# A change to a kernel

A Trainium2 kernel in raw Bass. Each change is traced through the code before it is run; then its result is given, and at the end why.

## The inputs

From the reference program:

~~~python
D_MODEL = 1024
BATCH = 1
SEQ = 512
DEPTH = 2
GRID_W = 64
CTX_LEN = 256
EPS = 1e-6
F32 = jnp.float32
N_EVEN = (DEPTH + 1) // 2
N_ODD = DEPTH // 2
DA_HEADS = 4
DA_QK_DIM = 64
DA_V_DIM = 2 * DA_QK_DIM
DA_SCALE = DA_QK_DIM ** -0.5
DA_QBLOCK = 128
ROPE_THETA = 10000.0
ROPE_PAIRS = DA_QK_DIM // 4
DA_QW = DA_HEADS * 2 * DA_QK_DIM
DA_VW = DA_HEADS * DA_V_DIM
DA_IN = 2 * DA_QW + DA_VW
GDN_HEADS = 4
GDN_DK = 128
GDN_DV = 128
GDN_CONV = 4
GDN_CHUNK = 64
GDN_W = GDN_HEADS * GDN_DK
GDN_VW = GDN_HEADS * GDN_DV
GDN_IN = 2 * GDN_W + 2 * GDN_VW + 4 * GDN_HEADS
L0_IN = DA_IN + GDN_IN
MIX0_OUT = DA_VW + GDN_VW
LRU_WIDTH = D_MODEL
LRU_BLOCKS = 8
LRU_BW = LRU_WIDTH // LRU_BLOCKS
LRU_CONV = 4
LRU_C = 8.0
FFN_HIDDEN = int(math.ceil(8 * D_MODEL / 3 / 256)) * 256
kernel_name = "hybrid_diffattn_gdn_rglru_prefix_dit"
~~~

The reference program's inputs, by name, type and shape:

~~~text
x: float32 [1, 512, 1024]
c: float32 [1, 1024]
ctx: float32 [1, 256, 1024]
c_ctx: float32 [1024]
ev_norm1: float32 [1, 1024]
ev_norm2: float32 [1, 1024]
ev_ada_w: float32 [1, 1024, 6144]
ev_ada_b: float32 [1, 6144]
ev_w_in: float32 [1, 1024, 3600]
ev_w_out: float32 [1, 1024, 1024]
ev_q_norm: float32 [1, 64]
ev_k_norm: float32 [1, 64]
ev_lam_q1: float32 [1, 64]
ev_lam_k1: float32 [1, 64]
ev_lam_q2: float32 [1, 64]
ev_lam_k2: float32 [1, 64]
ev_sub_norm: float32 [1, 128]
ev_gdn_conv: float32 [1, 4, 1536]
ev_gdn_a_log: float32 [1, 2, 4]
ev_gdn_dt_bias: float32 [1, 2, 4]
ev_gdn_o_norm: float32 [1, 128]
ev_ffn_w_gu: float32 [1, 1024, 5632]
ev_ffn_w_down: float32 [1, 2816, 1024]
od_norm1: float32 [1, 1024]
od_norm2: float32 [1, 1024]
od_ada_w: float32 [1, 1024, 6144]
od_ada_b: float32 [1, 6144]
od_w_in: float32 [1, 1024, 2048]
od_conv_w: float32 [1, 4, 1024]
od_conv_b: float32 [1, 1024]
od_w_r: float32 [1, 2, 8, 128, 128]
od_b_r: float32 [1, 2, 1024]
od_w_i: float32 [1, 2, 8, 128, 128]
od_b_i: float32 [1, 2, 1024]
od_lam: float32 [1, 2, 1024]
od_w_out: float32 [1, 1024, 1024]
od_ffn_w_gu: float32 [1, 1024, 5632]
od_ffn_w_down: float32 [1, 2816, 1024]
~~~

## The kernel

This version passes the check below. Parts that the changes do not touch are left out, as marked.

~~~python
import concourse.bass as bass
from concourse import mybir
import numpy as np
P = 128
D = 1024
KD = D // P
CT, LT = 256, 512
T = CT + LT
TC = T // 2
NTT = T // P
NCT = CT // P
CP, LP, TP = 2, 2 + CT + 2, 774
PADDED = TP - 4
F = 2816
KH = F // 2 // P
H = 4
EPS = 1e-6
LAMBDA_INIT = 0.2
GRID_W = 64
NU0 = 28
SCOLS = 16
def shape_constants():
# ... lines 23 to 44 left out
class Gemm:
    def __init__(self, name, n, k, kind, segs, after, flush=False):
        self.name, self.n, self.k, self.kind, self.segs, self.flush = name, n, k, kind, segs, flush
        self.act_out = {"both": n, "dve": 0, "act": n, "turns": n // 2}[kind]
        self.dve_out = {"both": n, "dve": n, "act": 0, "turns": n // 2}[kind]
        self.pend = None if after is None or after.flush else after.last_group
        self.last_group = segs[-1][2]
        self.ub = after.ub + after.n if after else 0
        self.ea = after.ea + after.act_out if after else 6
        self.ed = after.ed + after.dve_out if after else 6
def build(nc, A, out, stop=99, dump=None):
    f32, f32r = mybir.dt.float32, mybir.dt.float32r
    ALU, ACT, AX = mybir.AluOpType, mybir.ActivationFunctionType, mybir.AxisListType
    ds = bass.ds
    BASE = (nc.sbuf_base + 31) // 32 * 32
    place = [BASE]
    def at(off, name, shape, dt=f32):
        return nc.alloc_sbuf_tensor_at(name, [P] + list(shape), dt, offset=off)
    def region(nbytes):
        off = place[0]
        place[0] += (nbytes + 31) // 32 * 32
        return off
    R_X = region(4 * KD * T)
    R_Y = region(8 * KD * T)
    R_U = region(4 * NU0 * TP)
    R_W = region(4 * 2 * KH * P)
    R_S = region(8 * 2 * KH * P)
    R_A = region(4 * 2 * KD * P)
    X = at(R_X, "X", [KD, T])
    YH = at(R_Y, "YH", [KD, T], f32r)
    YL = at(R_Y + 4 * KD * T, "YL", [KD, T], f32r)
    U = at(R_U, "U", [NU0, TP])
    WRAW = at(R_W, "WRAW", [2, KH * P])
    WHI = at(R_S, "WHI", [2, KH * P], f32r)
    WLO = at(R_S + 4 * 2 * KH * P, "WLO", [2, KH * P], f32r)
    ARAW = at(R_A, "ARAW", [2, D])
    def small(name, shape, dt=f32):
        n = 4
        for s in shape:
            n *= s
        return at(region(n), name, shape, dt)
    CST = small("CST", [3, P])
    IDENT, ONES, HEADS = CST[:, 0, :], CST[:, 1, :], CST[:, 2, :]
    VT = small("VT", [3, P])
    SC = small("SC", [2 * KD])
    MOD = [small(f"MOD{l}", [48, 2]) for l in range(2)]
    AN = small("AN", [2, KD, 2])
    R_C = region(8 * D)
    ACC = at(R_C, "ACC", [2, D])
    EPSC = small("EPSC", [1])
    RS = at(R_U + 79872, "RS", [T])
    SQA = at(R_U + 82944, "SQA", [T])
    WSR = at(R_U + 82944, "WSR", [KD, SCOLS])
    WSH = at(R_U + 83456, "WSH", [KD, SCOLS], f32r)
    WSL = at(R_U + 83968, "WSL", [KD, SCOLS], f32r)
    SG = small("SG", [NTT, SCOLS])
    assert place[0] <= 229368, place[0]
    XTOK = at(R_U, "XTOK", [NTT, D])
    VR = at(R_U + 4 * NTT * D, "VR", [3, P])
    CR = at(R_U + 4 * NTT * D + 4 * 3 * P, "CR", [P])
    AFIRST = [at(R_Y, "AFIRST0", [6, 2 * D]), at(R_U + 28672, "AFIRST1", [2, 2 * D])]
    SQ = at(R_U + 67584, "SQ", [2, T])
    TMP = at(R_U + 67584 + 8 * T, "TMP", [2, T])
    VK = at(R_Y, "VK", [NTT, H * P])
    PR = at(R_Y + 12288, "PR", [2, 2, T])
    WT = at(R_Y + 24576, "WT", [2, T])
    ROPE = at(R_Y + 30720, "ROPE", [2, LT])
    HSQ = at(R_Y + 34816, "HSQ", [2, PADDED])
    HRS = at(R_Y + 40992, "HRS", [2, PADDED])
    GN = at(R_C, "GN", [16])
    AST = at(R_C + 64, "AST", [24, 8])
    LAM = at(R_C + 832, "LAM", [8])
    OA = at(R_U + 4 * 8 * TP, "OA", [H, T])
    CV = at(R_Y, "CV", [2, PADDED])
    KTOK = at(R_U, "KTOK", [NTT, H, P])
    VTOK = at(R_U + 12288, "VTOK", [NTT, H, P])
    OG = at(R_U + 4 * 20 * TP, "OG", [H, T])
# ... lines 122 to 125 left out
    TRI = at(R_Y + 40960, "TRI", [16, P])
    small_at = [R_C + 1024]
    def gdn_small(name):
        small_at[0] += 192
        return at(small_at[0] - 192, name, [6, 8])
    BETA, GX, GE, GZ, GZ2, GP, GG, GC, GL, EG, EGL, DEC, BEG = [gdn_small(n) for n in (
        "BETA", "GX", "GE", "GZ", "GZ2", "GP", "GG", "GC", "GL", "EG", "EGL", "DEC", "BEG")]
    ALDT = at(R_C + 1024 + 13 * 192, "ALDT", [2, 8])
    EAL = at(R_C + 1024 + 13 * 192 + 64, "EAL", [8])
    OSQ = at(R_U, "OSQ", [2, T])
    ORS = at(R_U + 8 * T, "ORS", [2, T])
    OT = at(R_U + 16 * T, "OT", [2, T])
    OGAIN = at(R_C + 4096, "OGAIN", [2])
    HH = at(R_U, "HH", [KH, T], f32r)
    HL = at(R_U + 4 * KH * T, "HL", [KH, T], f32r)
    SILU = at(R_U + 67584, "SILU", [T])
    HF = at(R_U + 67584 + 4 * T, "HF", [T])
    UG = at(R_U, "UG", [KD, LT])
    XR = at(R_U + 16384, "XR", [KD, TP])
    XC = at(R_U + 41152, "XC", [KD, TP])
    WG = at(R_U + 65920, "WG", [2, 2, KD, P])
    LB = [[at(off + 6176 * b, f"L{n}{b}", [2, PADDED]) for b, n in enumerate("RIA")]
          for off in (R_Y, R_Y + 18528, R_U + 16384)]
    LH = [at(R_Y + 37056, "LH0", [2, PADDED]), at(R_U + 16384 + 18528, "LH1", [2, PADDED])]
    LS = [at(R_C + 64 * b, f"LS{b}", [16]) for b in range(7)]
    OUTT = at(R_U, "OUTT", [LT // P, D])
    G = [nc.alloc_psum_tensor(f"G{s}", [P, 2, 512], f32) for s in range(2)]
    N = nc.alloc_psum_tensor("N", [P, 2, 512], f32)
    MA = nc.alloc_psum_tensor("MA", [P, 2, 512], f32)
    M, ADA = MA[:, 0, :], MA[:, 1, :]
    BANKS = [G[0][:, 0, :], G[0][:, 1, :], G[1][:, 0, :], G[1][:, 1, :]]
    WIN0 = Gemm("win0", NU0, KD, "both", [(0, 4, 2), (4, 8, 3), (8, 12, 4), (12, 14, None)], None)
# ... lines 158 to 169 left out
    GEMMS = [WIN0, WOUT0, GU0A, DN0A, GU0B, DN0B, WIN1X, WIN1G, WOUT1, GU1A, DN1A, GU1B, DN1B]
    sem = nc.alloc_semaphore
    cst_in, vec_in, x_in, ws_in = sem("cst_in"), sem("vec_in"), sem("x_in"), sem("ws_in")
    vr_zero, small_set = sem("vr_zero"), sem("small_set")
    vec_t, vt_set, sc_set = sem("vec_t"), sem("vt_set"), sem("sc_set")
    x_t = sem("x_t")
    raw_full = [sem("raw_full0"), sem("raw_full1")]
    hi_split, lo_split, mm_done = sem("hi_split"), sem("lo_split"), sem("mm_done")
    evac_act, evac_dve = sem("evac_act"), sem("evac_dve")
    ada_full = [sem("ada_full0"), sem("ada_full1")]
    ada_first = [sem(f"ada_first{b}") for b in range(4)]
    c_in, c_t, sqa_set = sem("c_in"), sem("c_t"), sem("sqa_set")
    ada_used, ada_red, mod_set, gain_set = sem("ada_used"), sem("ada_red"), sem("mod_set"), sem("gain_set")
    sq_done, sq_mm, rs_done, tmp_done, yh_done, yl_done = (
        sem("sq_done"), sem("sq_mm"), sem("rs_done"), sem("tmp_done"), sem("yh_done"), sem("yl_done"))
    ws_split, sg_mm, sg_set = sem("ws_split"), sem("sg_mm"), sem("sg_set")
    dump_in = sem("dump_in")
    rope_in, mask_in, ald_in = sem("rope_in"), sem("mask_in"), sem("ald_in")
    gn_set, lam_prod, lam_mm, lam_exp, lam_set = sem("gn_set"), sem("lam_prod"), sem("lam_mm"), sem("lam_exp"), sem("lam_set")
    hsq_done, hsq_mm, hln_done, hrs_done, hn_done = sem("hsq_done"), sem("hsq_mm"), sem("hln_done"), sem("hrs_done"), sem("hn_done")
    rope_sw, rope_cos, rope_done = sem("rope_sw"), sem("rope_cos"), sem("rope_done")
# ... lines 191 to 235 left out
    NVEC = len(rows) + len(halves)
    V0, V1, V2 = VT[:, 0, :], VT[:, 1, :], VT[:, 2, :]
    def wtile(w, k0, kn, col, n=P):
        return w[k0 * P:(k0 + kn) * P, :].rearrange("(k p) c -> p k c", p=P)[:, :, ds(col, n)]
    def sp_unit(sp, g, i, s, src):
        if not (isinstance(i, int) and g.ub + 2 * i + s < 2):
            sp.wait_ge(lo_split, g.ub + 2 * i + s - 1)
        sp.dma_start(WRAW[:, s, 0:g.k * P].rearrange("p (k c) -> p k c", c=P), src).then_inc(raw_full[s], 16)
    def act_hi(act, g, i, s):
        act.wait_ge(raw_full[s], 16 * (g.ub // 2 + i + 1))
        if not (isinstance(i, int) and g.ub + 2 * i + s < 2):
            act.wait_ge(mm_done, g.ub + 2 * i + s - 1)
        nc.scalar.activation(WHI[:, s, 0:g.k * P], WRAW[:, s, 0:g.k * P], ACT.Copy).then_inc(hi_split, 1)
    def act_stream(act, g, out, started=False, then=None):
        if not started:
            for s in range(2):
# ... lines 252 to 257 left out
        for s in range(2):
            if then:
                act_hi(act, then, 0, s)
            if out:
                out(g.n // 2 - 1, s)
    def sp_stream(sp, g, src, started=False):
        for i0, i1, gi in g.segs:
            def pair(i):
                for s in range(2):
                    if not (started and isinstance(i, int) and i == 0):
                        sp_unit(sp, g, i, s, src(i, s))
                    if gi is not None:
                        sp_ada(sp, gi, i - i0, s)
            first = i0
            if i0 == 0 or gi == 2:
                pair(i0)
                first = i0 + 1
            with sp.Fori(first, i1) as i:
                pair(i)
    def pe_stream(pe, g, chunks, hi, lo, ready):
        def product(i, s):
            return pe_products(s, g.k, chunks, hi, lo, ready if isinstance(i, int) and i == 0 and s == 0 else None)
        pe.wait_ge(evac_act, g.ea)
        pe.wait_ge(evac_dve, g.ed)
        def unit(i, s):
            pe.wait_ge(lo_split, g.ub + 2 * i + s + 1)
            if not (isinstance(i, int) and i == 0):
                if g.kind in ("both", "act"):
                    pe.wait_ge(evac_act, g.ea + 2 * i + s - 1)
                if g.kind in ("both", "dve"):
                    pe.wait_ge(evac_dve, g.ed + 2 * i + s - 1)
                if g.kind == "turns":
                    pe.wait_ge(evac_dve if s else evac_act, (g.ed if s else g.ea) + i)
            product(i, s).then_inc(mm_done, 1)
        pend = g.pend
        for i0, i1, gi in g.segs:
            unit(i0, 0)
            if pend is not None:
                pe_ada_sum(pe, pend)
            unit(i0, 1)
            with pe.Fori(i0 + 1, i1) as i:
                for s in range(2):
                    unit(i, s)
            pend = gi
        if g.flush and pend is not None:
            pe_ada_sum(pe, pend)
    def dve_stream(dve, g, out):
        pend = g.pend
        for i0, i1, gi in g.segs:
            for s in range(2):
                out(i0, s)
                if gi is not None:
                    dve_ada(dve, gi, 0, s)
                if pend is not None:
                    dve_mod(dve, pend)
                    pend = None
            with dve.Fori(i0 + 1, i1) as i:
                for s in range(2):
                    out(i, s)
                    if gi is not None:
                        dve_ada(dve, gi, i - i0, s)
            pend = gi
        if g.flush and pend is not None:
            dve_mod(dve, pend)
    def pool_lo(pool, g, norm=None):
        def low(i, s):
            pool.wait_ge(hi_split, g.ub + 2 * i + s + 1)
            nc.gpsimd.tensor_tensor(WLO[:, s, 0:g.k * P], WRAW[:, s, 0:g.k * P],
                                    WHI[:, s, 0:g.k * P].bitcast(f32), ALU.subtract).then_inc(lo_split, 1)
        def add(i, s):
            t0 = segs(norm)[0][0]
            u = 2 * i + s
            pool.wait_ge(sq_done, KD * norm + u + 1)
            pool.wait_ge(sqa_set, (KD + 1) * (norm - 1) + u + 1)
            nc.gpsimd.tensor_tensor(SQA[:, t0:T], SQA[:, t0:T], SQ[:, s, t0:T], ALU.add).then_inc(sqa_set, 1)
        if norm is None:
            with pool.Fori(0, g.n // 2) as i:
# ... lines 335 to 343 left out
        if norm == 3:
            pool.wait_ge(ug_set, KD)
        nc.gpsimd.memset(SQA[:], 0.0).then_inc(sqa_set, 1)
        with pool.Fori(1, g.n // 2) as i:
            for s in range(2):
# ... lines 349 to 352 left out
    def act_squares(act, g, norm):
        t0 = segs(norm)[0][0]
        def out(i, s):
            u = 2 * i + s
            act.wait_ge(evac_dve, g.ed + u + 1)
            act.wait_ge(sqa_set, (KD + 1) * (norm - 1) + u)
            nc.scalar.activation(SQ[:, s:s + 1, t0:T], X[:, ds(u, 1), t0:T], ACT.Square).then_inc(sq_done, 1)
        return out
    def pe_products(s, kn, chunks, hi, lo, ready=None):
        for k in range(kn):
            if ready:
                ready(k)
            wh, wl = WHI[:, s, k * P:(k + 1) * P], WLO[:, s, k * P:(k + 1) * P]
            for c, (t0, n) in enumerate(chunks):
                o = G[s][:, c, 0:n]
                nc.tensor.matmul(o, wl, hi[:, k, t0:t0 + n], start=k == 0, stop=False)
                nc.tensor.matmul(o, wh, lo[:, k, t0:t0 + n], start=False, stop=False)
                last = nc.tensor.matmul(o, wh, hi[:, k, t0:t0 + n], start=False, stop=k == kn - 1)
        return last
    PADS = [(0, CP), (CP + CT, LP), (LP + LT, TP)]
    pads_set = sem("pads_set")
    BOTH = [(0, TC), (TC, TC)]
    def slab(gi, k):
        w = A["ev_ada_w" if gi < 6 else "od_ada_w"][0]
        return w.rearrange("(k p) c -> p k c", p=P)[:, ds(k, 1), D * (gi % 6):D * (gi % 6 + 1)]
    def first_slab(k):
        return AFIRST[0][:, k, :] if k < 6 else AFIRST[1][:, k - 6, :]
    def sp_ada(sp, gi, j, s):
        r = 8 * (gi - 2) + 2 * j + s
        if not (isinstance(j, int) and r < 2):
            sp.wait_ge(ada_used, r - 1)
        sp.dma_start(ARAW[:, s:s + 1, :], slab(gi, 2 * j + s)).then_inc(ada_full[s], 16)
    def dve_ada(dve, gi, j, s):
        dve.wait_ge(ada_full[s], 16 * (4 * (gi - 2) + j + 1))
        if isinstance(j, int) and j == 0 and s == 0:
            dve.wait_ge(ada_red, gi)
        else:
            dve.wait_ge(ada_used, 8 * (gi - 2) + 2 * j + s)
        for c in range(2):
            if isinstance(j, int) and j == 0 and s == 0:
                last = nc.vector.tensor_scalar(ACC[:, c, :], ARAW[:, s, :], SC[:, c:c + 1], None, ALU.mult)
            else:
                last = nc.vector.scalar_tensor_tensor(ACC[:, c:c + 1, :], ARAW[:, s:s + 1, :], SC[:, ds(2 * (2 * j + s) + c, 1)],
                                                      ACC[:, c:c + 1, :], ALU.mult, ALU.add)
        last.then_inc(ada_used, 1)
    def pe_ada_sum(pe, gi):
        pe.wait_ge(ada_used, 8 * (gi - 1))
        for f in range(KD):
            for c in range(2):
                o = ADA[:, 16 * gi + 2 * f + c:16 * gi + 2 * f + c + 1]
                last = nc.tensor.matmul(o, ACC[:, c, f * P:(f + 1) * P], ONES[:, 0:1], start=True, stop=True)
        last.then_inc(ada_red, 1)
    def dve_mod(dve, gi):
        dve.wait_ge(ada_red, max(gi + 1, 2))
        l, v = gi // 6, gi % 6
        return nc.vector.tensor_tensor(
            MOD[l][:, 8 * v:8 * v + 8, :], ADA[:, 16 * gi:16 * gi + 16].rearrange("p (u c) -> p u c", c=2),
            V0[:, 32 + 48 * l + 8 * v:40 + 48 * l + 8 * v].unsqueeze(2).broadcast_to([P, KD, 2]), ALU.add).then_inc(mod_set, 1)
    def segs(n):
        return [(CT, T, 0)] if n == 3 else [(0, CT, 1), (CT, T, 0)]
    def nchunks(n):
        return [(CT, LT)] if n == 3 else BOTH
    def act_norm(act, n, between=None):
        t0 = segs(n)[0][0]
        chunks = nchunks(n)
# ... lines 418 to 424 left out
        for c, (a, m) in enumerate(chunks):
            nc.scalar.activation(RS[:, a:a + m], N[:, c, 0:m], ACT.Ln, bias=EPSC[:, 0:1], scale=1.0 / D).then_inc(rs_done, 1)
        act.wait_ge(rs_done, 3 * n + len(chunks))
        nc.scalar.activation(RS[:, t0:T], RS[:, t0:T], ACT.Exp, scale=-0.5).then_inc(rs_done, 1)
        if between:
            between()
# ... lines 431 to 436 left out
    def pe_norm_first(pe, k):
        pe.wait_ge(sq_done, k + 1)
        for c, (a, m) in enumerate(BOTH):
            last = nc.tensor.matmul(N[:, c, 0:m], ONES, SQ[:, k % 2, a:a + m], start=k == 0, stop=k == KD - 1)
        last.then_inc(sq_mm, 1)
    def pe_norm(pe, n):
        pe.wait_ge(sqa_set, (KD + 1) * n)
        for c, (a, m) in enumerate(nchunks(n)):
            last = nc.tensor.matmul(N[:, c, 0:m], ONES, SQA[:, a:a + m], start=True, stop=True)
        last.then_inc(sq_mm, 1)
    def ready_norm(pe, n):
        return lambda k: pe.wait_ge(yl_done, KD * n + k + 1)
    def dve_norm(dve, n):
        dve.wait_ge(rs_done, 3 * n + len(nchunks(n)) + 1)
        def scaled(k):
            if k >= 2:
                dve.wait_ge(yl_done, KD * n + k - 1)
            for a, b, cond in segs(n):
                last = nc.vector.scalar_tensor_tensor(TMP[:, k % 2, a:b], X[:, k, a:b], AN[:, n % 2, k, cond:cond + 1],
                                                      RS[:, a:b], ALU.mult, ALU.mult)
            last.then_inc(tmp_done, 1)
        scaled(0)
        for k in range(KD):
            if k + 1 < KD:
                scaled(k + 1)
            dve.wait_ge(yh_done, KD * n + k + 1)
            dve.wait_ge(tmp_done, KD * n + k + 1)
            for a, b, cond in segs(n):
                last = nc.vector.scalar_tensor_tensor(
                    YL[:, k, a:b], TMP[:, k % 2, a:b], MOD[n // 2][:, 24 * (n % 2) + k, cond:cond + 1],
                    YH[:, k, a:b].bitcast(f32), ALU.add, ALU.subtract)
            last.then_inc(yl_done, 1)
    def dve_gain(n):
        l = n // 2
        return nc.vector.scalar_tensor_tensor(
            AN[:, n % 2, :, :], MOD[l][:, 24 * (n % 2) + 8:24 * (n % 2) + 16, :], 1.0,
            V0[:, 8 * n:8 * n + 8].unsqueeze(2).broadcast_to([P, KD, 2]), ALU.add, ALU.mult)
    FLAT = [G[s][:].rearrange("p a b -> p (a b)") for s in range(2)]
    HC = PADDED // 2
    def act_headnorm(act, group, first, width, busy):
        nc.scalar.preload_act_table_set("natural_log_exp_and_others")
        def pair(i):
            for s in range(2):
                if not isinstance(i, int):
                    busy(i, s)
                nc.scalar.activation(HSQ[:, s:s + 1, :], U[:, ds(first + 2 * i + s, 1), CP:CP + PADDED],
                                     ACT.Square).then_inc(hsq_done, 1)
            for s in range(2):
                act.wait_ge(hsq_mm, 8 * group + 2 * i + s + 1)
                nc.scalar.activation(HRS[:, s, :].rearrange("p (a b) -> p a b", a=2), G[s][:, :, 0:HC], ACT.Ln,
                                     bias=EPSC[:, 0:1], scale=1.0 / width).then_inc(hln_done, 1)
                act.wait_ge(hln_done, 8 * group + 2 * i + s + 1)
                nc.scalar.activation(HRS[:, s, :], HRS[:, s, :], ACT.Exp, scale=-0.5).then_inc(hrs_done, 1)
        pair(0)
        with act.Fori(1, 4) as i:
            pair(i)
    def pe_headnorm(pe, group, matrix):
        with pe.Fori(0, 4) as i:
            for s in range(2):
                pe.wait_ge(hsq_done, 8 * group + 2 * i + s + 1)
                for c in range(2):
                    last = nc.tensor.matmul(G[s][:, c, 0:HC], matrix, HSQ[:, s, c * HC:(c + 1) * HC], start=True, stop=True)
                last.then_inc(hsq_mm, 1)
    def dve_headnorm(dve, group, first, i, s):
        dve.wait_ge(hrs_done, 8 * group + 2 * i + s + 1)
        u = U[:, ds(first + 2 * i + s, 1), CP:CP + PADDED]
        nc.vector.scalar_tensor_tensor(u, u, GN[:, ds(8 * group + 2 * i + s, 1)], HRS[:, s:s + 1, :],
                                       ALU.mult, ALU.mult).then_inc(hn_done, 1)
    ITEMS = [(qt, h) for qt in range(NTT) for h in range(H)]
    def qcol(qt):
        return CP + qt * P if qt < NCT else LP + (qt - NCT) * P
    def keys(qt):
        return (256, 512, NCT) if qt < NCT else (256, 1024, NTT)
    def pe_scores(pe, j):
        qt, h = ITEMS[j]
        for m in range(2):
            if j:
                pe.wait_ge(ex_done, 2 * (j - 1) + m + 1)
            r = slice(64 * m, 64 * m + 64)
            q = U[r, h, qcol(qt):qcol(qt) + P]
            last = nc.tensor.matmul(FLAT[m][:, 256:512], q, U[r, H + h, CP:CP + CT], start=True, stop=True)
            if qt >= NCT:
                last = nc.tensor.matmul(FLAT[m][:, 512:1024], q, U[r, H + h, LP:LP + LT], start=True, stop=True)
            last.then_inc(sc_mm, 1)
    def dve_softmax_max(dve, j):
        a, b, _ = keys(ITEMS[j][0])
        for m in range(2):
            dve.wait_ge(sc_mm, 2 * j + m + 1)
            nc.vector.reduce_max(AST[:, j, m:m + 1], FLAT[m][:, a:b], AX.X).then_inc(max_set, 1)
        for m in range(2):
            dve.wait_ge(max_set, 2 * j + m + 1)
            nc.vector.tensor_scalar(AST[:, j, 2 + m:3 + m], AST[:, j, m:m + 1], -0.125, None, ALU.mult).then_inc(nb_set, 1)
    def act_exp(act, j):
        a, b, _ = keys(ITEMS[j][0])
        for m in range(2):
            act.wait_ge(nb_set, 2 * j + m + 1)
            if j >= 2:
                act.wait_ge(wt_mm, j - 1)
            nc.scalar.activation(PR[:, j % 2, m, 0:b - a], FLAT[m][:, a:b], ACT.Exp, bias=AST[:, j, 2 + m:3 + m],
                                 scale=0.125, accum_out=AST[:, j, 4 + m:5 + m]).then_inc(ex_done, 1)
    def dve_combine(dve, j):
        a, b, _ = keys(ITEMS[j][0])
        n = b - a
        p0, p1 = PR[:, j % 2, 0, 0:n], PR[:, j % 2, 1, 0:n]
        dve.wait_ge(ex_done, 2 * j + 2)
        nc.vector.reciprocal(AST[:, j, 6:8], AST[:, j, 4:6]).then_inc(rec_set, 1)
        dve.wait_ge(rec_set, 3 * j + 1)
        nc.vector.tensor_scalar(AST[:, j, 7:8], AST[:, j, 7:8], LAM[:, 4:5], None, ALU.mult).then_inc(rec_set, 1)
        nc.vector.tensor_scalar(p0, p0, AST[:, j, 6:7], None, ALU.mult).then_inc(rec_set, 1)
        dve.wait_ge(rec_set, 3 * j + 3)
        nc.vector.scalar_tensor_tensor(p0, p1, AST[:, j, 7:8], p0, ALU.mult, ALU.add).then_inc(w_set, 1)
    NFLAT = N[:].rearrange("p a b -> p (a b)")
    OBANK = [M, ADA]
    def pe_weights_t(pe, j):
        _, _, kt = keys(ITEMS[j][0])
        pe.wait_ge(w_set, j + 1)
        if j:
            pe.wait_ge(wt_set, j)
        for t in range(kt):
            last = nc.tensor.transpose(NFLAT[:, t * P:(t + 1) * P], PR[:, j % 2, 0, t * P:(t + 1) * P], IDENT)
        last.then_inc(wt_mm, 1)
    def act_weights_t(act, j):
        _, _, kt = keys(ITEMS[j][0])
        act.wait_ge(wt_mm, j + 1)
        if j >= 2:
            act.wait_ge(pv_mm, j - 1)
        nc.scalar.activation(WT[:, j % 2, 0:kt * P], NFLAT[:, 0:kt * P], ACT.Copy).then_inc(wt_set, 1)
    def pe_values(pe, j):
        _, h = ITEMS[j]
        _, _, kt = keys(ITEMS[j][0])
        pe.wait_ge(wt_set, j + 1)
        if j >= 2:
            pe.wait_ge(oa_set, j - 1)
        for t in range(kt):
            last = nc.tensor.matmul(OBANK[j % 2][:, 0:P], VK[:, t, h * P:(h + 1) * P], WT[:, j % 2, t * P:(t + 1) * P],
                                    start=t == 0, stop=t == kt - 1)
        last.then_inc(pv_mm, 1)
    def act_output(act, j):
        qt, h = ITEMS[j]
        act.wait_ge(pv_mm, j + 1)
        nc.scalar.activation(OA[:, h, qt * P:(qt + 1) * P], OBANK[j % 2][:, 0:P], ACT.Copy).then_inc(oa_set, 1)
    def dve_softplus(dve, x, e, z, z2, p, done, count):
        def step(ins):
            nonlocal count
            count += 1
            ins.then_inc(done, 1)
            dve.wait_ge(done, count)
# ... lines 584 to 593 left out
    ORDER = [[0, 1, 2, 3, 4, 5], [1, 0, 5, 4, 3, 2]]
    GBANK = [[G[0][:, 0, :], G[0][:, 1, :], G[1][:, 0, :]], [G[1][:, 1, :], N[:, 0, :], N[:, 1, :]]]
    LEVELS = 7
    def heads(ap):
        return ap.rearrange("p (h c) -> p h c", c=P)
    def per_head(table, d, j):
        return table[:, j, 4 * d:4 * d + 4].unsqueeze(2).broadcast_to([P, H, P])
    def all_heads(mask):
        return mask.unsqueeze(1).broadcast_to([P, H, P])
# ... lines 603 to 621 left out
    def pe_finish(pe):
        for o in range(8):
            pe.wait_ge(osq_done, o + 1)
            if o >= 2:
                pe.wait_ge(oln_done, o - 1)
            for c in range(2):
                last = nc.tensor.matmul(G[o % 2][:, c, 0:TC], ONES, OSQ[:, o % 2, c * TC:(c + 1) * TC], start=True, stop=True)
            last.then_inc(osq_mm, 1)
# ... lines 630 to 652 left out
    MODF = [MOD[l][:].rearrange("p a b -> p (a b)") for l in range(2)]
    def dve_residual(dve, g, l, v):
        parts = ([(0, 0, CT, 0, 1), (0, CT, TC, CT, 0), (1, 0, TC, TC, 0)] if l == 0 else [(0, 0, LT, CT, 0)])
        def out(i, s):
            dve.wait_ge(mm_done, g.ub + 2 * i + s + 1)
            for c, a, b, t0, cond in parts:
                x = X[:, ds(2 * i + s, 1), t0:t0 + b - a]
                last = nc.vector.scalar_tensor_tensor(x, G[s][:, c:c + 1, a:b], MODF[l][:, ds(2 * (8 * v + 2 * i + s) + cond, 1)],
                                                      x, ALU.mult, ALU.add)
            last.then_inc(evac_dve, 1)
        dve_stream(dve, g, out)
    def ffn_tokens(l):
        return (2, 0, TC, slice(0, T)) if l == 0 else (1, 0, LT, slice(CT, T))
    def result(s, l):
        c, a, b, _ = ffn_tokens(l)
        return G[s][:, 0:c, a:b]
    def chunked(ap, l):
        return ap.rearrange("p (a b) -> p a b", a=ffn_tokens(l)[0])
    def act_gate_up(act, g, l, hb, then):
        tok = ffn_tokens(l)[3]
        def out(i, s):
            if s == 0:
                act.wait_ge(mm_done, g.ub + 2 * i + 1)
                if not (isinstance(i, int) and i == 0):
                    act.wait_ge(evac_dve, g.ed + i)
                nc.scalar.activation(chunked(SILU[:, tok], l), result(0, l), ACT.Silu).then_inc(evac_act, 1)
            else:
                act.wait_ge(evac_dve, g.ed + i + 1)
                nc.scalar.activation(HH[:, ds(i, 1), tok], HF[:, tok].unsqueeze(1), ACT.Copy).then_inc(hh_set, 1)
        act_stream(act, g, out, started=True, then=then)
    def dve_gate_up(dve, g, l, hb):
        tok = ffn_tokens(l)[3]
        def out(i, s):
            if s == 0:
                return
            dve.wait_ge(mm_done, g.ub + 2 * i + 2)
            dve.wait_ge(evac_act, g.ea + i + 1)
            if not (isinstance(i, int) and i == 0 and hb == 0):
                dve.wait_ge(hl_set, KH * hb + i)
            nc.vector.tensor_tensor(chunked(HF[:, tok], l), chunked(SILU[:, tok], l), result(1, l), ALU.mult).then_inc(evac_dve, 1)
            dve.wait_ge(hh_set, KH * hb + i + 1)
            dve.wait_ge(evac_dve, g.ed + i + 1)
            nc.vector.tensor_tensor(HL[:, ds(i, 1), tok], HF[:, tok].unsqueeze(1), HH[:, ds(i, 1), tok].bitcast(f32),
                                    ALU.subtract).then_inc(hl_set, 1)
        dve_stream(dve, g, out)
    def gate_up_src(l, half):
        w = A["ev_ffn_w_gu" if l == 0 else "od_ffn_w_gu"][0]
        return lambda i, s: wtile(w, 0, KD, F * s + KH * P * half + i * P)
    def down_src(l, half):
        w = A["ev_ffn_w_down" if l == 0 else "od_ffn_w_down"][0]
        return lambda i, s: wtile(w, KH * half, KH, (2 * i + s) * P)
    LAT = [(CT, LT)]
    FFNS = [(GU0A, DN0A, 0), (GU0B, DN0B, 0), (GU1A, DN1A, 1), (GU1B, DN1B, 1)]
    def act_ffn(act, hb):
        gu, dn, l = FFNS[hb]
        act_gate_up(act, gu, l, hb, dn)
        at_dn = GEMMS.index(dn)
        act_stream(act, dn, act_squares(act, dn, 2) if hb == 1 else None, started=True,
                   then=GEMMS[at_dn + 1] if at_dn + 1 < len(GEMMS) else None)
    def pe_ffn(pe, hb):
        gu, dn, l = FFNS[hb]
        chunks = BOTH if l == 0 else LAT
        pe_stream(pe, gu, chunks, YH, YL, ready_norm(pe, 1 + 2 * l) if hb % 2 == 0 else None)
        pe_stream(pe, dn, chunks, HH, HL, lambda k: pe.wait_ge(hl_set, KH * hb + k + 1))
    def dve_ffn(dve, hb):
        gu, dn, l = FFNS[hb]
        dve_gate_up(dve, gu, l, hb)
        dve_residual(dve, dn, l, 5)
    GB = [G[0], G[1], N, MA]
# ... lines 722 to 740 left out
        sp_stream(sp, WIN0, win0_src, started=True)
# ... lines 742 to 799 left out
    def _(pool):
        nc.gpsimd.memset(VR[:], 0.0).then_inc(vr_zero, 1)
        nc.gpsimd.memset(EPSC[:], EPS).then_inc(small_set, 1)
        pool.wait_ge(ws_split, 1)
        nc.gpsimd.tensor_tensor(WSL[:], WSR[:], WSH[:].bitcast(f32), ALU.subtract).then_inc(ws_split, 1)
        pool_lo(pool, WIN0)
        if stop == 1:
# ... lines 807 to 820 left out
        for n in range(6):
            for d in range(2):
                q, j = 2 * n + d, ORDER[d][n]
                if n:
                    pool.wait_ge(su_mm, q - 1)
                nc.gpsimd.tensor_tensor(gb["AB", d][:], all_heads(IDENT), per_head(GC, d, j), ALU.mult).then_inc(dg_set, 1)
            for d in range(2):
                q, j = 2 * n + d, ORDER[d][n]
# ... lines 829 to 881 left out
    def _(act):
        act.dma_start(XTOK[:, 0:NCT, :], A["ctx"][0].rearrange("(t p) d -> p t d", p=P)).then_inc(x_in, 16)
        act.dma_start(XTOK[:, NCT:NTT, :], A["x"][0].rearrange("(t p) d -> p t d", p=P)).then_inc(x_in, 16)
        act.wait_ge(c_t, 1)
        nc.scalar.activation(SC[:].rearrange("p (k c) -> p c k", c=2), M[:, 0:16].rearrange("p (c k) -> p c k", c=2),
                             ACT.Silu).then_inc(sc_set, 1)
        for q in range(0, 2 * NTT, 2):
            act.wait_ge(x_t, q + 1)
# ... lines 890 to 894 left out
        def first_splits():
            act.wait_ge(ws_in, 16)
            nc.scalar.activation(WSH[:], WSR[:], ACT.Copy).then_inc(ws_split, 1)
            for s in range(2):
                act_hi(act, WIN0, 0, s)
        act_norm(act, 0, first_splits)
        g = WIN0
        def out(i, s):
            act.wait_ge(mm_done, g.ub + 2 * i + s + 1)
            nc.scalar.activation(U[:, ds(2 * i + s, 1), LP + P:LP + LT], G[s][:, 1:2, 0:TC], ACT.Copy).then_inc(evac_act, 1)
        act_stream(act, g, out, started=True)
        if stop == 1:
            return
        act.wait_ge(evac_dve, g.ed + g.dve_out)
        act_headnorm(act, 0, 0, 64, lambda i, s: act.wait_ge(rope_done, 2 * i + s - 1))
        act.wait_ge(lam_mm, 1)
        nc.scalar.activation(LAM[:, 2:4], M[:, 0:2], ACT.Exp).then_inc(lam_exp, 1)
        for t in range(NTT):
            act.wait_ge(vk_t, t + 1)
            nc.scalar.activation(VK[:, t, :], N[:, t % 2, :], ACT.Copy).then_inc(vk_set, 1)
        for j in range(len(ITEMS) + 2):
            if j < len(ITEMS):
                act_exp(act, j)
            if 1 <= j <= len(ITEMS):
# ... lines 919 to 927 left out
        nc.scalar.activation(U[:, 24:28, CP:CP + PADDED], U[:, 24:28, CP:CP + PADDED], ACT.Silu)
        nc.scalar.activation(BETA[:], SG[:, :, 0:8], ACT.Sigmoid).then_inc(gate_act, 1)
        act.wait_ge(silu_done, 12)
        act_headnorm(act, 1, 12, 1, lambda i, s: act.wait_ge(hn_done, 7 + 2 * i + s))
# ... lines 932 to 991 left out
        def out(i, s):
            act.wait_ge(mm_done, WIN1X.ub + 2 * i + s + 1)
            nc.scalar.activation(XR[:, ds(2 * i + s, 1), LP + P:LP + LT], G[s][:, 1:2, 0:TC], ACT.Copy).then_inc(evac_act, 1)
        act_stream(act, WIN1X, out, started=True, then=WIN1G)
        def out(i, s):
            act.wait_ge(mm_done, WIN1G.ub + 2 * i + s + 1)
            nc.scalar.activation(UG[:, ds(2 * i + s, 1), :], G[s][:, 0:1, :], ACT.Gelu_apprx_tanh).then_inc(evac_act, 1)
# ... lines 999 to 1031 left out
        for k in range(KD):
            act.wait_ge(ug_set, k + 1)
            nc.scalar.activation(YH[:, k, CT:T], UG[:, k, :], ACT.Copy).then_inc(gyh_done, 1)
        act_stream(act, WOUT1, act_squares(act, WOUT1, 3), started=True, then=GU1A)
        act.wait_ge(evac_dve, WOUT1.ed + WOUT1.dve_out)
# ... lines 1037 to 1043 left out
    def _(pe):
        pe.wait_ge(cst_in, 16)
        pe.wait_ge(c_in, 32)
        nc.tensor.transpose(M[:, 0:16], CR[0:16, :], IDENT[0:16, 0:16]).then_inc(c_t, 1)
        pe.wait_ge(x_in, 32)
        for q in range(2 * NTT):
# ... lines 1050 to 1054 left out
            last.then_inc(x_t, 1)
        pe.wait_ge(vec_in, 16 * NVEC)
        pe.wait_ge(sc_set, 1)
        for t in range(3):
            last = nc.tensor.transpose(M[:, t * P:(t + 1) * P], VR[:, t, :], IDENT)
        last.then_inc(vec_t, 1)
        for k in range(KD):
            if k % 2 == 0:
                pe.wait_ge(ada_first[k // 2], 32)
            for f in range(2 * KD):
                last = nc.tensor.matmul(ADA[:, 2 * f:2 * f + 2], first_slab(k)[:, f * P:(f + 1) * P],
                                        SC[:, 2 * k:2 * k + 2], start=k == 0 and f == 0, stop=k == KD - 1,
                                        skip_group_check=True)
            if k == KD - 1:
                last.then_inc(ada_red, 2)
            pe_norm_first(pe, k)
        def first_ready(k):
            pe.wait_ge(yl_done, k + 1)
            if k == 0:
                pe.wait_ge(ws_split, 2)
                pe.wait_ge(vt_set, 1)
            for t in range(NTT):
                yh, yl = YH[:, k, t * P:(t + 1) * P], YL[:, k, t * P:(t + 1) * P]
                o = M[:, t * SCOLS:(t + 1) * SCOLS]
                nc.tensor.matmul(o, yl, WSH[:, k, :], start=k == 0 and t == 0, stop=False, skip_group_check=True)
                nc.tensor.matmul(o, yh, WSL[:, k, :], start=False, stop=False, skip_group_check=True)
                last = nc.tensor.matmul(o, yh, WSH[:, k, :], start=False, stop=k == KD - 1, skip_group_check=True)
            if k == KD - 1:
                last.then_inc(sg_mm, 1)
        pe_stream(pe, WIN0, BOTH, YH, YL, first_ready)
        if stop == 1:
            return
        pe.wait_ge(evac_act, WIN0.ea + WIN0.act_out)
        pe.wait_ge(evac_dve, WIN0.ed + WIN0.dve_out)
        pe_headnorm(pe, 0, HEADS)
        pe.wait_ge(lam_prod, 1)
        nc.tensor.matmul(M[:, 0:2], ONES[0:64, :], LAM[0:64, 0:2], start=True, stop=True).then_inc(lam_mm, 1)
        for t in range(NTT):
            if t >= 2:
# ... lines 1094 to 1097 left out
        pe.wait_ge(rope_done, 8)
        pe.wait_ge(vk_set, NTT)
        for j in range(len(ITEMS) + 2):
            if j < len(ITEMS):
# ... lines 1102 to 1112 left out
        for d in range(2):
            nc.tensor.matmul(M[:, 24 * d:24 * d + 24], TRI[:, d, :], GG[:, :, 4 * d:4 * d + 4], start=True, stop=True)
        nc.tensor.matmul(M[:, 48:96], ONES, GG[:], start=True, stop=True).then_inc(gate_mm, 1)
        pe.wait_ge(hn_done, 16)
        for t in range(NTT):
            for v in range(2):
# ... lines 1119 to 1122 left out
                last.then_inc(kv_t, 1)
        pe.wait_ge(kv_act, NTT)
        pe.wait_ge(kv_dve, NTT)
        def four(bank, lhs, rhs, sem_, **kw):
            for h in range(H):
                last = nc.tensor.matmul(bank[:, h * P:(h + 1) * P], lhs(h), rhs(h), start=True, stop=True)
            last.then_inc(sem_, 1)
        for n in range(6):
            for d in range(2):
# ... lines 1132 to 1134 left out
                if n:
                    pe.wait_ge(og_set, q - 1)
                    pe.wait_ge(s_set, q - 1)
                    pe.wait_ge(vn_set, q - 1)
                nc.tensor.matmul(GBANK[d][0], ONES, gb["AB", d][:].rearrange("p h c -> p (h c)"), start=True, stop=True).then_inc(row_mm, 1)
                four(GBANK[d][1], lambda h: U[:, 16 + h, c0:c0 + P], lambda h: U[:, 16 + h, c0:c0 + P], g_mm)
                four(GBANK[d][2], lambda h: U[:, 16 + h, c0:c0 + P], lambda h: U[:, 12 + h, c0:c0 + P], kq_mm)
# ... lines 1142 to 1196 left out
                    nc.tensor.matmul(o, gb["S", d][:, h, :], gb["QG", d][:, h, :], start=True, stop=False)
# ... lines 1198 to 1203 left out
        pe_finish(pe)
        pe_stream(pe, WOUT0, BOTH, YH, YL, lambda k: pe.wait_ge(oyl_done, k + 1))
        pe_norm(pe, 1)
        pe_ffn(pe, 0)
# ... lines 1208 to 1225 left out
        pe.wait_ge(sig_done, 4 * KD)
        pe_stream(pe, WOUT1, LAT, YH, YL, lambda k: pe.wait_ge(gyl_done, k + 1))
        pe_norm(pe, 3)
        pe_ffn(pe, 2)
# ... lines 1230 to 1237 left out
            last.then_inc(out_t, 1)
    @block.vector
    def _(dve):
        for q in range(1, 2 * NTT, 2):
            dve.wait_ge(x_t, q + 1)
            nc.vector.tensor_copy(X[:, 4:8, q // 2 * P:(q // 2 + 1) * P],
                                  BANKS[q % 4].rearrange("p (k c) -> p k c", c=P)).then_inc(evac_dve, 1)
        dve.wait_ge(vec_t, 1)
        nc.vector.tensor_copy(VT[:], M[:, 0:3 * P].rearrange("p (t c) -> p t c", c=P)).then_inc(vt_set, 1)
        dve.wait_ge(vt_set, 1)
        dve_mod(dve, 0)
        dve_mod(dve, 1)
        dve.wait_ge(mod_set, 2)
        dve_gain(0).then_inc(gain_set, 1)
        dve.wait_ge(gain_set, 1)
        dve_norm(dve, 0)
        dve.wait_ge(sg_mm, 1)
        nc.vector.tensor_copy(SG[:], M[:, 0:NTT * SCOLS].rearrange("p (t c) -> p t c", c=SCOLS)).then_inc(sg_set, 1)
        g = WIN0
        for a, b in PADS:
            nc.vector.memset(U[:, :, a:b], 0.0).then_inc(pads_set, 1)
        def out(i, s):
            dve.wait_ge(mm_done, g.ub + 2 * i + s + 1)
            nc.vector.tensor_copy(U[:, ds(2 * i + s, 1), CP:CP + CT], G[s][:, 0:1, 0:CT])
            nc.vector.tensor_copy(U[:, ds(2 * i + s, 1), LP:LP + P], G[s][:, 0:1, CT:TC]).then_inc(evac_dve, 1)
        dve_stream(dve, g, out)
        if stop == 1:
            return
        nc.vector.tensor_copy(GN[:, 0:4], V2[:, 48:49].broadcast_to([P, 4]))
        nc.vector.tensor_copy(GN[:, 4:8], V2[:, 49:50].broadcast_to([P, 4]))
        nc.vector.memset(GN[:, 8:12], float(P) ** -0.5)
        nc.vector.memset(GN[:, 12:16], 1.0).then_inc(gn_set, 1)
        nc.vector.tensor_tensor(LAM[:, 0:1], V2[:, 50:51], V2[:, 51:52], ALU.mult)
        nc.vector.tensor_tensor(LAM[:, 1:2], V2[:, 52:53], V2[:, 53:54], ALU.mult).then_inc(lam_prod, 1)
        dve.wait_ge(gn_set, 1)
        dve.wait_ge(rope_in, 16)
        swap = [(p + 16) % 32 for p in range(32)]
        for i in range(4):
            for s in range(2):
# ... lines 1277 to 1285 left out
                dve.wait_ge(rope_cos, 2 * i + s + 1)
                nc.vector.tensor_tensor(lat, sw, HRS[:, s:s + 1, 0:LT], ALU.add).then_inc(rope_done, 1)
        dve.wait_ge(lam_exp, 1)
        nc.vector.tensor_tensor(LAM[:, 4:5], LAM[:, 3:4], LAM[:, 2:3], ALU.subtract).then_inc(lam_set, 1)
        dve.wait_ge(lam_set, 1)
        nc.vector.tensor_scalar(LAM[:, 4:5], LAM[:, 4:5], -LAMBDA_INIT, None, ALU.add).then_inc(lam_set, 1)
        dve.wait_ge(lam_set, 2)
        for j in range(len(ITEMS) + 1):
# ... lines 1294 to 1297 left out
        if stop == 2:
            return
        dve.wait_ge(pads_set, 3)
        dve.wait_ge(oa_set, len(ITEMS))
        def conv(i):
            for s in range(2):
                cv = CV[:, s:s + 1, :]
                def tap(k):
                    return U[:, ds(12 + 2 * i + s, 1), k:k + PADDED], V2[:, ds(12 * k + 2 * i + s, 1)]
# ... lines 1307 to 1310 left out
                for a, k in enumerate((0, 1, 3)):
                    x, w = tap(k)
                    dve.wait_ge(cv_tap, 3 * (2 * i + s) + a + 1)
                    nc.vector.scalar_tensor_tensor(cv, x, w, cv, ALU.mult, ALU.add).then_inc(cv_tap if k < 3 else cv_done, 1)
        conv(0)
        with dve.Fori(1, 6) as i:
            conv(i)
        dve.wait_ge(ald_in, 32)
        nc.vector.tensor_tensor(GX[:], SG[:, :, 8:16], ALDT[:, 1, :].unsqueeze(1).broadcast_to([P, 6, 8]), ALU.add).then_inc(gate_dve, 1)
        with dve.Fori(0, 4) as i:
            for s in range(2):
# ... lines 1322 to 1337 left out
        for n in range(6):
            for d in range(2):
                q, j = 2 * n + d, ORDER[d][n]
                E, ET = gb["E", d][:], gb["ET", d][:]
# ... lines 1342 to 1350 left out
            for d in range(2):
                q, j = 2 * n + d, ORDER[d][n]
                E, ET = gb["E", d][:], gb["ET", d][:]
# ... lines 1354 to 1360 left out
            for d in range(2):
                dve.wait_ge(ab_set, 14 * n + d + 1)
                if n:
                    dve.wait_ge(su_mm, 2 * n + d - 1)
                nc.vector.tensor_tensor(gb["TB", d][:], all_heads(IDENT), gb["AB", d][:], ALU.subtract).then_inc(t_first, 1)
            for lv in range(1, LEVELS):
                for d in range(2):
                    dve.wait_ge(rp_mm, 12 * n + 2 * (lv - 1) + d + 1)
                    R = gb["RB", d][:]
                    nc.vector.tensor_tensor(R, R, heads(GBANK[d][2]), ALU.subtract).then_inc(r_upd, 1)
            for d in range(2):
                q, j = 2 * n + d, ORDER[d][n]
                S = gb["S", d][:]
                dve.wait_ge(o_mm, q + 1)
                og = OG[:, :, j * P:(j + 1) * P]
                if q:
                    dve.wait_ge(og_set, q)
                nc.vector.tensor_tensor(og, og, heads(GBANK[d][0]), ALU.add).then_inc(og_set, 1)
                nc.vector.tensor_tensor(S, S, per_head(EGL, d, j), ALU.mult).then_inc(sd_set, 1)
                dve.wait_ge(sd_set, q + 1)
                dve.wait_ge(su_mm, q + 1)
                nc.vector.tensor_tensor(S, S, heads(GBANK[d][1]), ALU.add).then_inc(s_set, 1)
        if stop == 3:
            return
# ... lines 1385 to 1406 left out
        def out(i, s):
            dve.wait_ge(mm_done, WIN1X.ub + 2 * i + s + 1)
            nc.vector.tensor_copy(XR[:, ds(2 * i + s, 1), CP:CP + CT], G[s][:, 0:1, 0:CT])
            nc.vector.tensor_copy(XR[:, ds(2 * i + s, 1), LP:LP + P], G[s][:, 0:1, CT:TC]).then_inc(evac_dve, 1)
        dve_stream(dve, WIN1X, out)
        dve.wait_ge(evac_dve, WIN1X.ed + WIN1X.dve_out)
        dve.wait_ge(evac_act, WIN1X.ea + WIN1X.act_out)
        dve.wait_ge(lpads_set, 3)
        with dve.Fori(0, KD) as k:
            xc = XC[:, ds(k, 1), CP:CP + PADDED]
            w = [V1[:, ds(74 + 8 * j + k, 1)] for j in range(4)]
            x = [XR[:, ds(k, 1), j:j + PADDED] for j in range(4)]
            nc.vector.tensor_scalar(xc, x[2], w[2], V1[:, ds(16 + k, 1)], ALU.mult, ALU.add).then_inc(lconv_tap, 1)
            for a, j in enumerate((0, 1, 3)):
                dve.wait_ge(lconv_tap, 3 * k + a + 1)
# ... lines 1422 to 1426 left out
        CTX, LATS = slice(0, CT), slice(LP - CP, LP - CP + LT)
# ... lines 1428 to 1465 left out
_INS = ["x", "c", "ctx", "c_ctx", "ev_norm1", "ev_norm2", "ev_ada_w", "ev_ada_b", "ev_w_in", "ev_w_out",
# ... lines 1467 to 1470 left out
def kernel(**inputs):
# ... lines 1472 to 1479 left out
    for name, a in given:
        arrays[f"in_{name}_dram"] = a
        aps[name] = nc.dram_tensor(f"in_{name}_dram", a.shape, _mybir.dt.from_np(a.dtype), kind="ExternalInput").ap()
    out = nc.dram_tensor("out_0_dram", (1, LT, D), _mybir.dt.float32, kind="ExternalOutput").ap()
# ... lines 1484 to 1487 left out
~~~

## The check

Each version is built for the chip and then run in the instruction-level simulator with its race detector on. The run must end, and the outputs must be finite and agree with the reference within bounds. A version can fail by a data race, a semaphore race, a deadlock, NaN or inf, wrong values, a read of memory that it has not written, or a refusal by the build. The simulator fills memory that was never written with NaN and refuses most reads of bytes that still belong to an earlier tile.

## Change 1, to the kernel above

~~~diff
--- before.py
+++ after.py
@@ -97,6 +97,7 @@
     WSR = at(R_U + 82944, "WSR", [KD, SCOLS])
     WSH = at(R_U + 83456, "WSH", [KD, SCOLS], f32r)
     WSL = at(R_U + 83968, "WSL", [KD, SCOLS], f32r)
+    SGF = at(R_U + 67584 + 8 * T, "SGF", [T])
     SG = small("SG", [NTT, SCOLS])
     assert place[0] <= 229368, place[0]
     XTOK = at(R_U, "XTOK", [NTT, D])
@@ -178,7 +179,8 @@
     evac_act, evac_dve = sem("evac_act"), sem("evac_dve")
     ada_full = [sem("ada_full0"), sem("ada_full1")]
     ada_first = [sem(f"ada_first{b}") for b in range(4)]
-    c_in, c_t, sqa_set = sem("c_in"), sem("c_t"), sem("sqa_set")
+    c_in, c_t, sqa_set, sg_t = sem("c_in"), sem("c_t"), sem("sqa_set"), sem("sg_t")
+    acc_set = sem("acc_set")
     ada_used, ada_red, mod_set, gain_set = sem("ada_used"), sem("ada_red"), sem("mod_set"), sem("gain_set")
     sq_done, sq_mm, rs_done, tmp_done, yh_done, yl_done = (
         sem("sq_done"), sem("sq_mm"), sem("rs_done"), sem("tmp_done"), sem("yh_done"), sem("yl_done"))
@@ -274,7 +276,7 @@
                 first = i0 + 1
             with sp.Fori(first, i1) as i:
                 pair(i)
-    def pe_stream(pe, g, chunks, hi, lo, ready):
+    def pe_stream(pe, g, chunks, hi, lo, ready, after_first=None):
         def product(i, s):
             return pe_products(s, g.k, chunks, hi, lo, ready if isinstance(i, int) and i == 0 and s == 0 else None)
         pe.wait_ge(evac_act, g.ea)
@@ -295,6 +297,8 @@
             if pend is not None:
                 pe_ada_sum(pe, pend)
             unit(i0, 1)
+            if after_first and i0 == 0:
+                after_first()
             with pe.Fori(i0 + 1, i1) as i:
                 for s in range(2):
                     unit(i, s)
@@ -396,7 +400,10 @@
                                                       ACC[:, c:c + 1, :], ALU.mult, ALU.add)
         last.then_inc(ada_used, 1)
     def pe_ada_sum(pe, gi):
-        pe.wait_ge(ada_used, 8 * (gi - 1))
+        if gi:
+            pe.wait_ge(ada_used, 8 * (gi - 1))
+        else:
+            pe.wait_ge(acc_set, KD)
         for f in range(KD):
             for c in range(2):
                 o = ADA[:, 16 * gi + 2 * f + c:16 * gi + 2 * f + c + 1]
@@ -1061,27 +1068,33 @@
         for k in range(KD):
             if k % 2 == 0:
                 pe.wait_ge(ada_first[k // 2], 32)
-            for f in range(2 * KD):
-                last = nc.tensor.matmul(ADA[:, 2 * f:2 * f + 2], first_slab(k)[:, f * P:(f + 1) * P],
+            for f in range(KD):
+                last = nc.tensor.matmul(ADA[:, 16 + 2 * f:18 + 2 * f], first_slab(k)[:, D + f * P:D + (f + 1) * P],
                                         SC[:, 2 * k:2 * k + 2], start=k == 0 and f == 0, stop=k == KD - 1,
                                         skip_group_check=True)
             if k == KD - 1:
-                last.then_inc(ada_red, 2)
+                last.then_inc(ada_red, 1)
             pe_norm_first(pe, k)
+        pe_ada_sum(pe, 0)
         def first_ready(k):
             pe.wait_ge(yl_done, k + 1)
             if k == 0:
                 pe.wait_ge(ws_split, 2)
-                pe.wait_ge(vt_set, 1)
-            for t in range(NTT):
-                yh, yl = YH[:, k, t * P:(t + 1) * P], YL[:, k, t * P:(t + 1) * P]
-                o = M[:, t * SCOLS:(t + 1) * SCOLS]
-                nc.tensor.matmul(o, yl, WSH[:, k, :], start=k == 0 and t == 0, stop=False, skip_group_check=True)
-                nc.tensor.matmul(o, yh, WSL[:, k, :], start=False, stop=False, skip_group_check=True)
-                last = nc.tensor.matmul(o, yh, WSH[:, k, :], start=False, stop=k == KD - 1, skip_group_check=True)
+                pe.wait_ge(rs_done, 3)
+            for c, (a, n) in enumerate(BOTH):
+                o = N[0:SCOLS, c, 0:n]
+                nc.tensor.matmul(o, WSL[:, k, :], YH[:, k, a:a + n], start=k == 0, stop=False)
+                nc.tensor.matmul(o, WSH[:, k, :], YL[:, k, a:a + n], start=False, stop=False)
+                last = nc.tensor.matmul(o, WSH[:, k, :], YH[:, k, a:a + n], start=False, stop=k == KD - 1)
             if k == KD - 1:
                 last.then_inc(sg_mm, 1)
-        pe_stream(pe, WIN0, BOTH, YH, YL, first_ready)
+        def after_first():
+            pe.wait_ge(sg_t, 1)
+            for t in range(NTT):
+                last = nc.tensor.transpose(M[:, t * SCOLS:(t + 1) * SCOLS], SGF[0:SCOLS, t * P:(t + 1) * P],
+                                           IDENT[0:SCOLS, 0:SCOLS])
+            last.then_inc(sg_mm, 1)
+        pe_stream(pe, WIN0, BOTH, YH, YL, first_ready, after_first)
         if stop == 1:
             return
         pe.wait_ge(evac_act, WIN0.ea + WIN0.act_out)
@@ -1244,6 +1257,20 @@
                                   BANKS[q % 4].rearrange("p (k c) -> p k c", c=P)).then_inc(evac_dve, 1)
         dve.wait_ge(vec_t, 1)
         nc.vector.tensor_copy(VT[:], M[:, 0:3 * P].rearrange("p (t c) -> p t c", c=P)).then_inc(vt_set, 1)
+        for k in range(KD):
+            if k % 2 == 0:
+                dve.wait_ge(ada_first[k // 2], 32)
+            if k == 0:
+                dve.wait_ge(sc_set, 1)
+            else:
+                dve.wait_ge(acc_set, k)
+            for c in range(2):
+                if k == 0:
+                    last = nc.vector.tensor_scalar(ACC[:, c, :], first_slab(k)[:, 0:D], SC[:, c:c + 1], None, ALU.mult)
+                else:
+                    last = nc.vector.scalar_tensor_tensor(ACC[:, c, :], first_slab(k)[:, 0:D], SC[:, 2 * k + c:2 * k + c + 1],
+                                                          ACC[:, c, :], ALU.mult, ALU.add)
+            last.then_inc(acc_set, 1)
         dve.wait_ge(vt_set, 1)
         dve_mod(dve, 0)
         dve_mod(dve, 1)
@@ -1252,15 +1279,17 @@
         dve.wait_ge(gain_set, 1)
         dve_norm(dve, 0)
         dve.wait_ge(sg_mm, 1)
-        nc.vector.tensor_copy(SG[:], M[:, 0:NTT * SCOLS].rearrange("p (t c) -> p t c", c=SCOLS)).then_inc(sg_set, 1)
+        nc.vector.tensor_copy(SGF[0:SCOLS].rearrange("p (a b) -> p a b", a=2), N[0:SCOLS, :, 0:TC]).then_inc(sg_t, 1)
         g = WIN0
-        for a, b in PADS:
-            nc.vector.memset(U[:, :, a:b], 0.0).then_inc(pads_set, 1)
         def out(i, s):
             dve.wait_ge(mm_done, g.ub + 2 * i + s + 1)
             nc.vector.tensor_copy(U[:, ds(2 * i + s, 1), CP:CP + CT], G[s][:, 0:1, 0:CT])
             nc.vector.tensor_copy(U[:, ds(2 * i + s, 1), LP:LP + P], G[s][:, 0:1, CT:TC]).then_inc(evac_dve, 1)
         dve_stream(dve, g, out)
+        dve.wait_ge(sg_mm, 2)
+        nc.vector.tensor_copy(SG[:], M[:, 0:NTT * SCOLS].rearrange("p (t c) -> p t c", c=SCOLS)).then_inc(sg_set, 1)
+        for a, b in PADS:
+            nc.vector.memset(U[:, :, a:b], 0.0).then_inc(pads_set, 1)
         if stop == 1:
             return
         nc.vector.tensor_copy(GN[:, 0:4], V2[:, 48:49].broadcast_to([P, 4]))
~~~

### Trace

1. The hunks, in the diff's order.
   - SGF is placed at R_U + 73728, 3072 bytes.
   - Semaphores sg_t and acc_set are added.
   - pe_stream gains after_first, called after unit(0, 1).
   - pe_ada_sum for gi = 0 waits on acc_set instead of ada_used.
   - The PE slab loop now does only modulation group 1 into ADA columns 16..31 and increments ada_red by 1. pe_ada_sum(pe, 0) follows.
   - first_ready writes N[0:16, c, 0:384] instead of M, and the `vt_set` wait goes. after_first transposes SGF into M.
   - DVE builds ACC from the first halves of the slabs.
   - DVE copies N to SGF before the stream. The SG copy and the three pad memsets of U move behind dve_stream.

2. ADA counts.
   - The slab loop's last matmul gives ada_red = 1, and pe_ada_sum(0) gives 2. `dve_mod` waits for max(gi+1, 2) = 2 for gi 0 and 1. dve_ada for gi = 2 waits ada_red >= 2. The old value was also 2, so later counts are unchanged.
   - Bits: start at k = 0, f = 0 clears the ADA bank, and the other columns then overwrite and accumulate.
   - The gi = 0 sums come after k = 7 with start=True. The Trainium skill's PSUM page says this clears bits, not data, so columns 16..31 keep their finished values.

3. ACC.
   - Trip k = 0 waits ada_first[0] = 32 and sc_set, then writes both c halves. acc_set becomes 1.
   - Trip 1 waits for 1, trip 4 waits ada_first[2] and acc_set 4, and trip 7 leaves acc_set at 8.
   - PE waits `acc_set, KD` = 8. The next ACC write, dve_ada's first for gi = 2, waits ada_red 2, after the sums have read ACC.
   - Operands are SBUF tensors with a [P,1] scalar, which is legal on this engine.

4. Are slabs overwritten too early? AFIRST0 covers 49152 bytes from R_Y, the same bytes as YH and YL. DVE's own YL writes follow its slab reads, which are known complete by then: PE's gi = 0 sums wait `acc_set` 8, and DVE waits ada_red 2 behind them. The PE reads end before ada_red = 2, which DVE awaits before dve_norm. The YH writer sits in the left-out part of act_norm, so its wait on tmp_done cannot be quoted. DVE's tmp_done comes after the ACC loop.

5. N reuse. The ACT Ln instructions read N and increment rs_done to 2, and the Exp makes 3. first_ready at k = 0 waits `rs_done, 3`, so PE overwrites N after those reads. Each chunk is 384 fp32 columns in its own bank, with start at k = 0 and stop at k = 7. Stationary WSH[:, k, :] is 128 by 16, giving 16 output partitions, which matches N[0:SCOLS].

6. Does after_first deadlock?
   - PE: product(0, 0) sets sg_mm = 1, then unit(0, 1) needs only lo_split = 2, then `pe.wait_ge(sg_t, 1)`.
   - DVE: dve_norm, wait sg_mm 1, SGF copy, sg_t = 1, then the stream.
   - DVE does not wait for sg_mm 2 until the whole stream is out, by which time PE has passed the transposes. There is no cycle.

7. SGF bytes.
   - SGF spans R_U + 73728..76800. TMP slot 0 is exactly this range. The last readers of TMP are ACT, covered by yh_done 8, and DVE itself, both before the SGF copy.
   - U units are 774 * 4 = 3096 bytes, so SGF lies in U[23] (71208..74304) and U[24] (74304..77400).
   - Unit 23 is evacuated after mm_done >= 24, incremented by a PE matmul issued after the transposes. The skill's TensorE page has matmuls start and complete in program order, so SGF is read before either unit is overwritten.
   - The pads of U[23] and U[24] also touch SGF, and the moved memset waits sg_mm 2 on that account.

8. M. The VT copy from M precedes the SGF copy on DVE, and sg_t gates the transposes, so the removed vt_set wait is replaced. Six transposes of [16, 128] give 96 columns. `dve.wait_ge(sg_mm, 2)` precedes the SG copy. The next PE write to M is the lam matmul, behind lam_prod, which DVE issues after that copy.

9. The moved pads. PADS is (0, 2), (258, 260), (772, 774), for all 28 units. Who reads those columns, and what ordered them before?
   - act_headnorm reads `U[:, ds(first + 2 * i + s, 1), CP:CP + PADDED]`, which is columns 2..772, so it includes the middle pad 258..260.
   - Before the change the memsets preceded every `out` copy on DVE, a FIFO queue. ACT's wait on the final evac_dve value therefore came after them.

10. After the change DVE runs: the copy of unit 27 with evac_dve at g.ed + 28, wait sg_mm 2, the SG copy, then the three memsets, which increment pads_set.
    - ACT runs act_stream, `act.wait_ge(evac_dve, g.ed + g.dve_out)`, which is met by unit 27's copy, then `act_headnorm(act, 0, 0, 64, ...)`.
    - In pair(0), i is an int, so `busy` is skipped and Square reads U[0] and U[1] directly. Nothing on ACT waits on pads_set, sg_set or any later DVE event here.
    - The only other instruction between is the preload of the table set, which is not a synchronisation.

11. Could something unseen order it? The lines from that evac_dve wait to the Square are all printed. The left-out act_stream lines stand before it on ACT and could not sensibly await memsets that follow DVE's whole stream. DVE's `gn_set` and rope work comes later still, and ACT's `rope_done` wait exists only for i >= 1, demanding 2i + s - 1. For pair(0) the read of U[0, 258:260] and the memset of the same bytes have no order.

12. Is it a read of unwritten bytes instead? U[0] columns 258 and 259 are bytes 1032..1040 of R_U, which held XTOK, so they are written and finite; but until the memset they still belong to XTOK, so a Square that ran first might be refused for that too. The two pad columns feed only their own HSQ columns through the sums, so a stale read would hardly spread to real tokens. The detector still sees an unordered write and read.

13. Among the other pad readers, conv has `dve.wait_ge(pads_set, 3)` and is on DVE itself. That one is safe.

14. Weighing. The ACC, ADA, N, M and SGF changes all close. The certain fault is the pad memset of U (DVE) against the first Squares of act_headnorm (ACT), ordered only by an evac_dve count that now precedes the memsets. The forecast is a data race on U columns 258..260.

Verdict before the run: it fails with a data race (chance of passing: 4 in 100).

### Result

The version failed with a data race.

~~~text
RaceCondition: Single-core race (core 0)
WRITE(U_52) without proper synchronization with prior op READ(U_52) which is Activation instruction #94, but this WRITE is only synchronized with Activation instructions through #91.
Prior Instruction I-1887 : ACT Activation out=[dt.float32@HSQ_83_set:[[1540, 128], [1, 770]]] in=[dt.float32@U_52_set+2:[[21672, 128], [1, 770]], 0, 1, 0] func=ActivationFunctionType.Square  update:S[hsq_done]++1
Current Instruction I-11282 : DVE Memset out=[dt.float32@U_52_set+258:[[21672, 128], [774, 28], [1, 2]]] mode=Const constant=0  update:S[pads_set]++1
~~~

## Trying a fix

Step 10 found it: the READ is ACT's Square I-1887 (#94) of U[0], offset 2, 770 long; the WRITE is DVE's Memset I-11282 at offset 258, ordered only after Activations through #91. ACT's first headnorm has to wait for pads_set 3.

~~~diff
--- before.py
+++ after.py
@@ -914,4 +914,5 @@
             return
         act.wait_ge(evac_dve, g.ed + g.dve_out)
+        act.wait_ge(pads_set, 3)
         act_headnorm(act, 0, 0, 64, lambda i, s: act.wait_ge(rope_done, 2 * i + s - 1))
         act.wait_ge(lam_mm, 1)
~~~

Three memsets each raise pads_set by one, so 3 puts every pad write before the Squares, and later ACT reads of U follow. DVE reaches the memsets after its stream and sg_mm 2, neither of which needs the headnorm, so no cycle forms. The SGF lifetime stays guarded. The remaining risk is a second fault in the ACC, N or SGF changes that this race hid, or one in left-out lines. Chance of passing: 88 in 100.

The patched version passed the check.

The run confirms that `act.wait_ge(pads_set, 3)` cures the race in the simulator, and no second fault showed; the patched version was not run on a chip. All of the change stays. Given up is the overlap of the three memsets with the table preload and the first Squares. Zeroing the pads of units 0 to 22, which SGF does not touch, before `dve_stream` would also order them through `evac_dve`, but no run tested that.

## Why change 1 failed

The Trainium skill's architecture page has the engines run in parallel and meet only through semaphores, so a count covers only what is ordered before the increment, and nothing that its engine does after it. In the kernel before the change the memsets preceded the evacuations on DVE's queue, and the final `evac_dve` count covered them.

By the code, a chip's outputs should survive the race (not run): the head norm works column by column, and the scores read none of the pad columns.

The trace in hindsight. The forecast was right, and steps 9 to 11 decided it. Step 4 left the YH writer's wait open because those lines of act_norm are left out. Step 11 supposed that the left-out act_stream lines hold no wait on the memsets; the message bears that out. The patched version keeps the ACC, ADA, N, M and SGF changes unaltered and passes, so steps 2 to 8 met no objection in the simulator.

To carry over. When a write is moved behind the instruction whose semaphore increment used to come after it on the same queue, check every other engine that waits on that count and then reads or writes those bytes, padding columns inside wide slices included.
